# A change to a kernel

A Trainium2 kernel in Tile. Each change is traced through the code before it is run; then its result is given, and at the end why.

## The reference

~~~python
import jax, jax.numpy as jnp
from jax import lax
import numpy as np
D_MODEL = 1024
BATCH = 1
SEQ = 2048
DEPTH = 1
N_META = 16
ATT_HEAD_DIM = 128
ATT_HEADS = D_MODEL // ATT_HEAD_DIM
ATT_WIDTH = ATT_HEADS * ATT_HEAD_DIM
LRU_WIDTH = D_MODEL
LRU_BLOCK_DIM = 64
LRU_BLOCKS = LRU_WIDTH // LRU_BLOCK_DIM
MIX_WIDTH = ATT_WIDTH + LRU_WIDTH
IN_WIDTH = 4 * ATT_WIDTH + 2 * LRU_WIDTH
CONV_WIDTH = 4
LRU_C = 8.0
Q_BLOCK = 128
RMS_EPS = 1e-6
kernel_name = "hymba_stickbreak_rglru_hybrid"
def rmsnorm(x, g):
    xf = x.astype(jnp.float32)
    y = xf * lax.rsqrt(jnp.mean(xf * xf, axis=-1, keepdims=True) + RMS_EPS)
    return (y * g.astype(jnp.float32)).astype(x.dtype)
def stick_breaking_attention(q, k, v):
    B, T, _ = q.shape
    pad = Q_BLOCK - N_META
    Tp = T + pad
    nb = Tp // Q_BLOCK
    scale = 1.0 / np.sqrt(ATT_HEAD_DIM).astype(np.float32)
    def to_heads(t):
        t = jnp.pad(t.astype(jnp.float32), ((0, 0), (pad, 0), (0, 0)))
        return t.reshape(B, Tp, ATT_HEADS, ATT_HEAD_DIM).transpose(0, 2, 1, 3)
    qh, kh, vh = to_heads(q), to_heads(k), to_heads(v)
    q_blocks = qh.reshape(B, ATT_HEADS, nb, Q_BLOCK, ATT_HEAD_DIM).transpose(2, 0, 1, 3, 4)
    kpos = jnp.arange(Tp)
    def one_block(args):
        i, qi = args
        qpos = i * Q_BLOCK + jnp.arange(Q_BLOCK)
        mask = (kpos[None, :] < qpos[:, None]) & (kpos[None, :] >= pad)
        z = jnp.einsum('bhqd,bhkd->bhqk', qi, kh) * scale
        log_beta = jax.nn.log_sigmoid(z)
        log_1m = jnp.where(mask, log_beta - z, 0.0)
        suffix = lax.cumsum(log_1m, axis=3, reverse=True) - log_1m
        w = jnp.where(mask, jnp.exp(log_beta + suffix), 0.0)
        return jnp.einsum('bhqk,bhkd->bhqd', w, vh)
    o = lax.map(one_block, (jnp.arange(nb), q_blocks))
    o = o.transpose(1, 0, 3, 2, 4).reshape(B, Tp, ATT_WIDTH)[:, pad:]
    return o.astype(q.dtype)
def rglru_branch(x, conv_w, conv_b, gate_a_w, gate_a_b, gate_x_w, gate_x_b, lru_lambda):
    B, T, _ = x.shape
    xp = jnp.pad(x, ((0, 0), (CONV_WIDTH - 1, 0), (0, 0)))
    xc = conv_b + sum(xp[:, j:j + T] * conv_w[j] for j in range(CONV_WIDTH))
    xb = xc.reshape(B, T, LRU_BLOCKS, LRU_BLOCK_DIM)
    r = jax.nn.sigmoid(jnp.einsum('btni,nij->btnj', xb, gate_a_w).reshape(B, T, LRU_WIDTH) + gate_a_b)
    i = jax.nn.sigmoid(jnp.einsum('btni,nij->btnj', xb, gate_x_w).reshape(B, T, LRU_WIDTH) + gate_x_b)
    log_a = (LRU_C * r.astype(jnp.float32)) * jax.nn.log_sigmoid(lru_lambda.astype(jnp.float32))
    a = jnp.exp(log_a)
    b = jnp.sqrt(-jnp.expm1(2.0 * log_a)) * (i * xc).astype(jnp.float32)
    def combine(left, right):
        a1, b1 = left
        a2, b2 = right
        return a1 * a2, a2 * b1 + b2
    _, h = lax.associative_scan(combine, (a, b), axis=1)
    return h.astype(x.dtype)
def hybrid_layer(h, pre_g, post_g, w_in, w_out, att_out_g, lru_out_g, conv_w, conv_b,
                 gate_a_w, gate_a_b, gate_x_w, gate_x_b, lru_lambda):
    u = rmsnorm(h, pre_g)
    p = u @ w_in
    A = ATT_WIDTH
    q, k, v, g_att, x_lru, g_lru = jnp.split(p, [A, 2 * A, 3 * A, 4 * A, 4 * A + LRU_WIDTH], axis=-1)
    att = rmsnorm(stick_breaking_attention(q, k, v), att_out_g) * jax.nn.silu(g_att)
    lru = rglru_branch(x_lru, conv_w, conv_b, gate_a_w, gate_a_b, gate_x_w, gate_x_b, lru_lambda)
    lru = rmsnorm(lru, lru_out_g) * jax.nn.silu(g_lru)
    y = jnp.concatenate([att, lru], axis=-1) @ w_out
    return h + rmsnorm(y, post_g)
def setup_inputs(seed: int = 0) -> dict:
    key = jax.random.key(seed)
    ks = jax.random.split(key, 16)
    f32 = jnp.float32
    x = jax.random.normal(ks[0], (BATCH, SEQ, D_MODEL), f32)
    meta_tokens = jax.random.normal(ks[1], (N_META, D_MODEL), f32)
    pre_g = 1.0 + 0.02 * jax.random.normal(ks[2], (DEPTH, D_MODEL), f32)
    post_g = 1.0 + 0.02 * jax.random.normal(ks[3], (DEPTH, D_MODEL), f32)
    w_in = jax.random.normal(ks[4], (DEPTH, D_MODEL, IN_WIDTH), f32) * D_MODEL ** -0.5
    w_out = jax.random.normal(ks[5], (DEPTH, MIX_WIDTH, D_MODEL), f32) * MIX_WIDTH ** -0.5
    att_out_g = 1.0 + 0.02 * jax.random.normal(ks[6], (DEPTH, ATT_WIDTH), f32)
    lru_out_g = 1.0 + 0.02 * jax.random.normal(ks[7], (DEPTH, LRU_WIDTH), f32)
    conv_w = jax.random.normal(ks[8], (DEPTH, CONV_WIDTH, LRU_WIDTH), f32) * CONV_WIDTH ** -0.5
    conv_b = 0.1 * jax.random.normal(ks[9], (DEPTH, LRU_WIDTH), f32)
    gate_a_w = jax.random.normal(ks[10], (DEPTH, LRU_BLOCKS, LRU_BLOCK_DIM, LRU_BLOCK_DIM), f32) * LRU_BLOCK_DIM ** -0.5
    gate_a_b = 0.1 * jax.random.normal(ks[11], (DEPTH, LRU_WIDTH), f32)
    gate_x_w = jax.random.normal(ks[12], (DEPTH, LRU_BLOCKS, LRU_BLOCK_DIM, LRU_BLOCK_DIM), f32) * LRU_BLOCK_DIM ** -0.5
    gate_x_b = 0.1 * jax.random.normal(ks[13], (DEPTH, LRU_WIDTH), f32)
    a_c = jax.random.uniform(ks[14], (DEPTH, LRU_WIDTH), f32, 0.9, 0.999)
    a0 = a_c ** (1.0 / LRU_C)
    lru_lambda = jnp.log(a0) - jnp.log1p(-a0)
    return {"x": x, "meta_tokens": meta_tokens, "pre_g": pre_g, "post_g": post_g,
            "w_in": w_in, "w_out": w_out, "att_out_g": att_out_g, "lru_out_g": lru_out_g,
            "conv_w": conv_w, "conv_b": conv_b, "gate_a_w": gate_a_w, "gate_a_b": gate_a_b,
            "gate_x_w": gate_x_w, "gate_x_b": gate_x_b, "lru_lambda": lru_lambda}
def reference(x, meta_tokens, pre_g, post_g, w_in, w_out, att_out_g, lru_out_g, conv_w, conv_b,
              gate_a_w, gate_a_b, gate_x_w, gate_x_b, lru_lambda):
    B = x.shape[0]
    meta = jnp.broadcast_to(meta_tokens.astype(x.dtype)[None], (B, N_META, D_MODEL))
    h = jnp.concatenate([meta, x], axis=1)
    for l in range(DEPTH):
        h = hybrid_layer(h, pre_g[l], post_g[l], w_in[l], w_out[l], att_out_g[l], lru_out_g[l],
                         conv_w[l], conv_b[l], gate_a_w[l], gate_a_b[l], gate_x_w[l], gate_x_b[l],
                         lru_lambda[l])
    return h[:, N_META:]
_drawn_inputs = setup_inputs
def setup_inputs(seed=0):
    import zlib
    import numpy as np
    out = dict(_drawn_inputs(seed))
    spreads = {}
    factors = {'pre_g': 2.768,
     'post_g': 4.242,
     'att_out_g': 5.473,
     'lru_out_g': 5.939,
     'gate_a_b': 5.026,
     'gate_x_b': 3.06}
    for name, (base, spread) in spreads.items():
        noise = np.random.default_rng([zlib.crc32(name.encode()), seed]).standard_normal(out[name].shape)
        drawn = base * np.exp(spread * noise) if base else spread * noise
        out[name] = __import__('jax').numpy.asarray(drawn.astype(out[name].dtype))
    for name, factor in factors.items():
        out[name] = (out[name] * factor).astype(out[name].dtype)
    return out
~~~

## The kernel

This version passes the check below. Parts that the changes do not touch are left out, as marked.

~~~python
# ... lines 1 to 3 stand in the diff
from concourse import mybir
from concourse.masks import make_identity
F32 = mybir.dt.float32
F32R = mybir.dt.float32r
F16 = mybir.dt.float16
AF = mybir.ActivationFunctionType
ALU = mybir.AluOpType
AX = mybir.AxisListType
PSUM = bass.MemoryType.PSUM
DRAM = bass.MemoryType.DRAM
BF16 = mybir.dt.bfloat16
P = 128
D = 1024
KT = D // P
NM = 16
S = 2048
T = NM + S
H = 8
NQ = S // P
# ... lines 23 to 27 left out
VSC = 2.0 ** -21
WS = 16384.0
NB = 1 + 2 * NQ
CW, CB, GAB, GXB, LAM, LRG, ATG = 0, 32, 40, 48, 56, 64, 72
NPP = 80
# ... lines 33 to 41 left out
def segments(n):
    cols = NM + P * n
    m = -(-cols // 1024)
    base, extra = divmod(n, m)
    sizes = [base] * m
    for j in range(extra):
        sizes[m - 1 - j] += 1
    out, b = [], 0
    for j, s in enumerate(sizes):
        out.append((b, s, j == 0))
        b += s
    return out[::-1]
def hybrid_layer(nc, tc, I, out):
    import contextlib
    act, dve, pool, pe, sp = nc.scalar, nc.vector, nc.gpsimd, nc.tensor, nc.sync
# ... lines 57 to 59 left out
    dram = es.enter_context(tc.tile_pool(name="scratch", bufs=1, space=DRAM))
    al_d = [dram.tile([KT, P, 512], F32, name=f"al_d{g}") for g in range(4)]
    aa_d = [dram.tile([KT, P, 512], F32, name=f"aa_d{g}") for g in range(4)]
    yl_d = dram.tile([S, D], F32, name="yl_d")
    const = es.enter_context(tc.tile_pool(name="const", bufs=1))
    pp = const.tile([P, NPP], F32, name="pp")
# ... lines 66 to 70 left out
    nsp = const.tile([P, KT], F32, name="nsp")
    nsp_m = const.tile([P, KT], F32, name="nsp_m")
    nsp_m2 = const.tile([P, KT], F32, name="nsp_m2")
    rl = const.tile([P, NQ], F32, name="rl")
    ra = const.tile([P, NQ], F32, name="ra")
    acc_l = const.tile([P, S], F32, name="acc_l")
    acc_a = const.tile([P, S], F32, name="acc_a")
    prm = lambda base, j: pp[:, base + j:base + j + 1]
    kp = es.enter_context(tc.tile_pool(name="kqv", bufs=1))
    sg = es.enter_context(tc.tile_pool(name="seg", bufs=2))
    op = es.enter_context(tc.tile_pool(name="o", bufs=2))
    sm = es.enter_context(tc.tile_pool(name="small", bufs=4))
    psz = es.enter_context(tc.tile_pool(name="psz", bufs=2, space=PSUM))
    pso = es.enter_context(tc.tile_pool(name="pso", bufs=1, space=PSUM))
    p1 = contextlib.ExitStack()
    up = p1.enter_context(tc.tile_pool(name="u", bufs=1))
    wp = p1.enter_context(tc.tile_pool(name="w", bufs=2))
    st = p1.enter_context(tc.tile_pool(name="stage", bufs=4))
    p2 = contextlib.ExitStack()
    rp = p2.enter_context(tc.tile_pool(name="rows", bufs=4, side="right"))
    sl = p2.enter_context(tc.tile_pool(name="lstage", bufs=1, side="right"))
    psm = p1.enter_context(tc.tile_pool(name="psm", bufs=2, space=PSUM))
# ... lines 93 to 95 left out
    def frow():
        return sg.tile([P, 1040], F32, name="row", bufs=5)
    def row():
        return rp.tile([P, 1036], F32, name="lrow")
    def stage(tag):
        return (st if tag == "sa" else sl).tile([P, 512], F32, name=tag, bufs=2)
    def load_w(col, home=None, raw=None):
        if raw is None:
            raw = wp.tile([P, KT, P], F32, name="wraw", bufs=1)
        else:
            raw = raw[:, :D].rearrange("p (k c) -> p k c", k=KT)
        if home is None:
            wH = wp.tile([P, KT, P], F16, name="wH", bufs=3)
            wL = wp.tile([P, KT, P], F16, name="wL", bufs=3)
        else:
            wH, wL = (home.bitcast(F16)[:, x * D:(x + 1) * D].rearrange("p (k c) -> p k c", k=KT) for x in range(2))
        sp.dma_start(out=raw, in_=I["w_in"][col])
        m = sm.tile([P, 4], F32, name="wm", bufs=6)
# ... lines 114 to 119 stand in the diff
        dve.tensor_scalar(out=m[:, 1:2], in0=m[:, 1:2], scalar1=1e-30, scalar2=2.0 ** -W_EXP, op0=ALU.max, op1=ALU.mult)
        dve.tensor_scalar(out=m[:, 1:2].bitcast(I32), in0=m[:, 1:2].bitcast(I32), scalar1=0x7F800000, scalar2=None,
                          op0=ALU.bitwise_and)
        dve.reciprocal(out=m[:, 3:4], in_=m[:, 1:2])
# ... lines 124 to 131 stand in the diff
        for kt in range(KT):
            for a, b in ((wH, uH), (wH, uL), (wL, uH)):
# ... lines 134 to 140 stand in the diff
        return t
    def norm_tile(src, rows, t0):
        xt = frow()
        x2 = sg.tile([P, 1024], F32, name="w") if t0 // P % 2 else sg.tile([P, 1024], F32, name="wT", bufs=3)
        sp.dma_start(out=xt[:rows, :D], in_=src)
        ss = sm.tile([P, 1], F32, name="ss")
        act.activation(out=x2[:rows, :D], in_=xt[:rows, :D], func=AF.Square, accum_out=ss[:rows])
        act.activation(out=ss[:rows], in_=ss[:rows], func=AF.Sqrt, bias=eps[:rows], scale=1.0 / D)
        dve.reciprocal(out=ss[:rows], in_=ss[:rows])
        pool.tensor_tensor(out=xt[:rows, :D], in0=xt[:rows, :D], in1=pgt[:rows], op=ALU.mult)
        xh, xl = x2.bitcast(F16)[:, :D], x2.bitcast(F16)[:, D:2 * D]
# ... lines 152 to 154 left out
        if t0 < PE_T:
# ... lines 156 to 159 left out
            act.copy(out=uH[:, :, t0:t0 + rows], in_=z[:, 0, :, :rows])
            dve.tensor_copy(out=uL[:, :, t0:t0 + rows], in_=z[:, 1, :, :rows])
            return
        sp.dma_start_transpose(uH[:, :, t0:t0 + rows], xh[:rows])
        sp.dma_start_transpose(uL[:, :, t0:t0 + rows], xl[:rows])
    KV_CH = [(0, 144), (144, 384), (528, 512), (1040, 512), (1552, 512)]
    kqv = {}
# ... lines 167 to 187 stand in the diff
            kqv["vl"] = sm.tile([P, len(KV_CH)], F32, name="vl", bufs=2)
            kqv["vu"] = unscale(w, 1.0 / VSC)
        v = kqv["v"]
        c0, n = KV_CH[j]
        a = kp.tile([P, 1040], F32, name="va")
        if j == 0:
# ... lines 194 to 200 stand in the diff
        t = stage("sv").bitcast(F16).rearrange("p (x c) -> p x c", x=2)
        act.copy(out=t[:, 0, :n], in_=d)
        dve.tensor_tensor(out=t[:, 1, :n], in0=d, in1=t[:, 0, :n], op=ALU.subtract)
        o = 0
        if j == 0:
            tm = sm.tile([P, P], F16, name="tm", bufs=1)
            pool.memset(tm[:, 3 * NM:], 0.0)
            for x, y in enumerate((0, 0, 1)):
                dve.tensor_copy(out=tm[:, x * NM:(x + 1) * NM], in_=t[:, y, 0:NM])
            sp.dma_start_transpose(v[:, 0:1, :], tm)
            o = NM
        b0, nb = (c0 + o - NM) // P, (n - o) // P
        dve.tensor_scalar(out=kqv["vb"][:, b0:b0 + nb].unsqueeze(2),
                          in0=a[:, 1 + o:1 + n].rearrange("p (b c) -> p b c", c=P)[:, :, P - 1:P],
                          scalar1=kqv["vu"], scalar2=None, op0=ALU.mult)
        for x in range(2):
            sp.dma_start_transpose(v[:, 1 + x * NQ + b0:1 + x * NQ + b0 + nb, :], t[:, x, o:n])
    def z_scale(wq, wk):
# ... lines 219 to 274 stand in the diff
        dve.scalar_tensor_tensor(out=g[:, :n], in0=ps[:, :n], scalar=w, in1=g[:, :n], op0=ALU.mult, op1=ALU.mult)
        return g
    def att_out(h, g, o, vsc):
        cs = slice(g * 512, (g + 1) * 512)
        ot = op.tile([P, 512], F32, name="ot")
        for i in range(4):
            c = slice(i * P, (i + 1) * P)
            act.activation(out=ot[:, c], in_=o[:, c], func=AF.Identity, scale=vsc,
                           bias=kqv["vb"][:, 4 * g + i:4 * g + i + 1])
        sq = op.tile([P, 512], F32, name="sq", bufs=1)
        act.activation(out=sq, in_=ot, func=AF.Square)
        if h == 0:
            pool.tensor_scalar(out=acc_a[:, cs], in0=sq, scalar1=1.0, scalar2=0.0, op0=ALU.mult, op1=ALU.add)
        else:
            pool.tensor_tensor(out=acc_a[:, cs], in0=acc_a[:, cs], in1=sq, op=ALU.add)
# ... lines 290 to 301 stand in the diff
    X_CH = split_chunks(HT, 3)
    def decay():
        lam = pp[:, LAM:LAM + KT]
        y = sm.tile([P, KT], F32, name="y", bufs=1)
        s2 = sm.tile([P, KT], F32, name="s2", bufs=1)
        pol = sm.tile([P, KT], F32, name="pol", bufs=1)
        dve.scalar_tensor_tensor(out=y, in0=lam, scalar=-1.0, in1=lam, op0=ALU.mult, op1=ALU.min)
        act.activation(out=y, in_=y, func=AF.Exp)
        dve.tensor_scalar(out=s2, in0=y, scalar1=2.0, scalar2=None, op0=ALU.add)
# ... lines 311 to 320 left out
        dve.scalar_tensor_tensor(out=nsp, in0=pol, scalar=2.0, in1=y, op0=ALU.mult, op1=ALU.add)
        dve.tensor_scalar(out=nsp, in0=nsp, scalar1=8.0, scalar2=None, op0=ALU.mult)
        dve.tensor_scalar(out=nsp_m, in0=nsp, scalar1=-1.0, scalar2=None, op0=ALU.mult)
        dve.tensor_scalar(out=nsp_m2, in0=nsp, scalar1=-2.0, scalar2=None, op0=ALU.mult)
    def lru_gates_w(c):
        raw = sl.tile([P, 2, P], F32, name="graw", bufs=1)
        gH = sl.tile([P, 2, P], F32R, name="gH", bufs=1)
        gL = sl.tile([P, 2, P], F32R, name="gL", bufs=1)
        sp.dma_start(out=raw, in_=I["gates"][c])
# ... lines 330 to 336 stand in the diff
            if half == 0:
                pool.memset(xs[0][:, 0:3], 0.0)
# ... lines 339 to 400 stand in the diff
                n = min(512 - a, HT - o)
                dve.scalar_tensor_tensor(out=gt[:, a:a + n], in0=hs[half][:, o:o + n], scalar=prm(LRG, c),
                                         in1=gt[:, a:a + n], op0=ALU.mult, op1=ALU.mult)
                a += n
            sp.dma_start(out=al_d[g][c], in_=gt)
    def inv_rms(acc, i0, n, dst, home, pt):
        for g in range(i0, i0 + n, 4):
            b3 = home().bitcast(BF16)
            a = acc[:, g * P:g * P + 512]
            for x in range(3):
                part = b3[:, x * 512:(x + 1) * 512]
                act.copy(out=part, in_=a)
                if x < 2:
                    dve.tensor_tensor(out=a, in0=a, in1=part, op=ALU.subtract)
            for i in range(4):
                for x in range(3):
                    pe.matmul(out=pt[:, g + i:g + i + 1], lhsT=b3[:, x * 512 + i * P:x * 512 + (i + 1) * P], rhs=onesb[:, 0:1],
                              start=(x == 0), stop=(x == 2))
        s = slice(i0, i0 + n)
        act.activation(out=dst[:, s], in_=pt[:, s], func=AF.Sqrt, bias=eps, scale=1.0 / D)
        dve.reciprocal(out=dst[:, s], in_=dst[:, s])
    sp.dma_start(out=pp, in_=I["pp"])
# ... lines 423 to 427 left out
    sp.dma_start(out=pgt, in_=I["pre_g"])
    dve.tensor_reduce(out=gm[:, 0:1], in_=pgt, axis=AX.X, op=ALU.max, apply_absolute_value=True)
    dve.tensor_scalar(out=gm[:, 0:1], in0=gm[:, 0:1], scalar1=1e-15, scalar2=2.0 ** -U_EXP, op0=ALU.max, op1=ALU.mult)
    dve.tensor_scalar(out=ius.bitcast(I32), in0=gm[:, 0:1].bitcast(I32), scalar1=0x7F800000, scalar2=None,
                      op0=ALU.bitwise_and)
    dve.reciprocal(out=gm[:, 3:4], in_=ius)
    pool.tensor_scalar(out=pgt, in0=pgt, scalar1=gm[:, 3:4], scalar2=0.0, op0=ALU.mult, op1=ALU.add)
# ... lines 435 to 449 stand in the diff
    norm_tile(I["meta"], NM, 0)
    done, xdone, xs = 0, 0, []
    for j, (c0, n) in enumerate(KV_CH):
        while NM + P * done < c0 + n:
            norm_tile(I["x"][done * P:(done + 1) * P, :], P, NM + P * done)
            if done < 3:
                prefetch(row() if done == 2 else None, None if done == 2 else row())
            done += 1
        if j == 4:
            gw = lru_gates_w(0)
            hs = lru_mix(0, xs[:1], gw)
        if j == 0:
            wk = take("k0")
        elif j == 1:
            wv, wq, wx = take("v0"), take("q0"), take("xl0")
# ... lines 465 to 476 left out
    def load_wo(half, homes, c0=0, c1=KT):
        ws = []
        for c in range(c0, c1):
            raw = lw["ar"].tile([P, D], F32, name="araw")
            wH, wL = homes(c)
            sp.dma_start(out=raw, in_=I["w_out"][half * D + c * P:half * D + (c + 1) * P, :])
            act.copy(out=wH, in_=raw)
            dve.tensor_tensor(out=wL, in0=raw, in1=wH, op=ALU.subtract)
            ws.append((wH, wL))
        return ws
    lw = {}
    def load_early():
        lw["ar"] = es.enter_context(tc.tile_pool(name="ar", bufs=3, side="right"))
# ... lines 490 to 567 stand in the diff
    psy = es.enter_context(tc.tile_pool(name="psy", bufs=3, space=PSUM))
    def home_wo(c):
        pool = lw["wo"] if c < 2 else wo
        return tuple(pool.tile([P, D], F32R, name=f"wo{x}{c}") for x in "HL")
    def home_att(c):
        if c == 0:
            return tuple(kp.tile([P, D], F32R, name=n) for n in ("kH", "kL"))
        if c == 1:
            return tuple(kp.tile([P, D], F32R, name=n) for n in ("qH", "qL"))
# ... lines 577 to 582 left out
            return tuple(sg.tile([P, D], F32R, name="wT", bufs=3) for _ in range(2))
        return home_wo((8, 9, 0)[c - 5])
    def out_proj(src, tt, ws):
        raw = lw["ar"].tile([P, KT, P], F32, name="araw")
# ... lines 587 to 589 left out
        sp.dma_start(out=raw, in_=src[g][:, :, o * P:(o + 1) * P].rearrange("c p t -> p c t"))
        act.copy(out=aH, in_=raw)
        dve.tensor_tensor(out=aL, in0=raw, in1=aH, op=ALU.subtract)
        for half in range(2):
            ps = psy.tile([P, 512], F32, name="y")
            cs = slice(512 * half, 512 * half + 512)
            k = 0
            for c in range(KT):
                wH, wL = ws[c]
# ... lines 599 to 606 left out
        gt = op.tile([P, 512], F32, name="ot")
        for i in range(12 if g == 2 else 12, 4 * g + 4):
            attend(i, zs, o)
        ot = att_out(H - 1, g, o, vsc)
        att_gate(H - 1, g, None, None, ot, gt)
    for tt in range(NQ):
        for half, cs, ps in out_proj(al_d, tt, ws):
# ... lines 614 to 618 left out
    sp.dma_start(out=pg[:, :D], in_=I["post_g"])
    for tt in range(NQ):
        rs = slice(tt * P, (tt + 1) * P)
# ... lines 622 to 624 left out
        sp.dma_start(out=yl[:, :D], in_=yl_d[rs, :])
        sp.dma_start(out=xt[:, :D], in_=I["x"][rs, :])
        ss = sm.tile([P, 2], F32, name="ss")
        for half, cs, ps in out_proj(aa_d, tt, ws):
# ... lines 629 to 635 left out
        for half in range(2):
# ... lines 637 to 645 left out
    pp = np.concatenate([cw] + [col(f[n][0]) for n in ("conv_b", "gate_a_b", "gate_x_b", "lru_lambda",
                                                       "lru_out_g", "att_out_g")], axis=1)
    ga, gx = (f[n][0].reshape(KT, 2, 64, 64) for n in ("gate_a_w", "gate_x_w"))
    g = np.stack([np.concatenate([ga[:, 0], gx[:, 0]], axis=2), np.concatenate([gx[:, 1], ga[:, 1]], axis=2)], axis=2)
    gates = np.concatenate([g, g], axis=1)
# ... lines 651 to 675 left out
~~~

## The check

Each version is built for the chip and then run in the instruction-level simulator with its race detector on. The run must end, and the outputs must be finite and agree with the reference within bounds. A version can fail by a data race, a semaphore race, a deadlock, NaN or inf, wrong values, a read of memory that it has not written, or a refusal by the build. The simulator fills memory that was never written with NaN and refuses most reads of bytes that still belong to an earlier tile. Tile gives a tile its slot at its first write; tiles of one tag take their slots in the order in which the code first writes them, while other ready work may be reordered; a deadlock over slots is found when the kernel is built. The race detector takes semaphore waits and drains, with what follows from them, as order. Queue order serves between TensorE's matmuls and transposes, except in the row-tile case below; on another engine it does not order a compute instruction's write after an earlier compute instruction's read, whatever the distance. It also counts as data races, when nothing orders them, two engines on one PSUM bank and 32-partition quadrant, reads included; two matmuls from different row tiles of one tiling mode into one bank and quadrant; and two Pool instructions in which different Q7 cores both read or both write the same 16 partitions, the cores being counted from each operand's start partition. A wait on an engine's compute instruction covers its earlier compute instructions. Most reads of SBUF or PSUM bytes last written under another tensor's name are refused, padding included.

## Change 1, to the kernel above

~~~diff
--- before.py
+++ after.py
@@ -1,3 +1,4 @@
+import heapq
 import numpy as np
 import concourse.bass as bass
 import concourse.tile as tile
@@ -114,6 +115,7 @@
         dve.tensor_reduce(out=m[:, 0:1], in_=raw, axis=AX.XY, op=ALU.max, apply_absolute_value=True)
         dg = sm.tile([P, P], BF16, name="dg", bufs=1)
         dve.tensor_scalar(out=dg, in0=identb, scalar1=m[:, 0:1], scalar2=None, op0=ALU.mult)
+        yield
         ps = psm.tile([P, 512], F32, name="mm")
         pe.matmul(out=ps[:, :P], lhsT=onesb, rhs=dg, start=True, stop=True)
         dve.tensor_reduce(out=m[:, 1:2], in_=ps[:, :P], axis=AX.X, op=ALU.max)
@@ -124,8 +126,12 @@
         dve.tensor_scalar(out=m[:, 2:3], in0=m[:, 1:2], scalar1=ius, scalar2=None, op0=ALU.mult)
         act.activation(out=wH, in_=raw, func=AF.Copy, scale=m[:, 3:4])
         dve.scalar_tensor_tensor(out=wL, in0=raw, scalar=m[:, 3:4], in1=wH, op0=ALU.mult, op1=ALU.subtract)
-        return wH, wL, m[:, 2:3]
+        yield wH, wL, m[:, 2:3]
     def proj(w, c0, n):
+        for ps in proj_steps(w, c0, n):
+            pass
+        return ps
+    def proj_steps(w, c0, n):
         wH, wL, _ = w
         ps = psm.tile([P, 512], F32, name="mm")
         k = 0
@@ -134,7 +140,7 @@
                 pe.matmul(out=ps[:, :n], lhsT=a[:, kt, :], rhs=b[:, kt, c0:c0 + n],
                           start=(k == 0), stop=(k == 3 * KT - 1))
                 k += 1
-        return ps
+            yield ps
     def unscale(w, f):
         t = sm.tile([P, 1], F32, name="us", bufs=6)
         dve.tensor_scalar(out=t, in0=w[2], scalar1=f, scalar2=None, op0=ALU.mult)
@@ -167,21 +173,21 @@
     def pair(ps, n, hi, lo):
         act.activation(out=hi, in_=ps[:, :n], func=AF.Copy, scale=PSC)
         dve.scalar_tensor_tensor(out=lo, in0=ps[:, :n], scalar=PSC, in1=hi, op0=ALU.mult, op1=ALU.subtract)
-    def k_chunk(h, w, j):
+    def k_chunk(h, w, j, ps=None):
         if j == 0:
             kqv["kH"] = kp.tile([P, T], F16, name="kH")
             kqv["kL"] = kp.tile([P, T], F16, name="kL")
         c0, n = KV_CH[j]
-        pair(proj(w, c0, n), n, kqv["kH"][:, c0:c0 + n], kqv["kL"][:, c0:c0 + n])
-    def q_chunk(h, w, j):
+        pair(ps or proj(w, c0, n), n, kqv["kH"][:, c0:c0 + n], kqv["kL"][:, c0:c0 + n])
+    def q_chunk(h, w, j, ps=None):
         if j == 0:
             kqv["qH"] = kp.tile([P, S], F16, name="qH")
             kqv["qL"] = kp.tile([P, S], F16, name="qL")
         c0, n = KV_CH[j]
         if j == 0:
             c0, n = NM, n - NM
-        pair(proj(w, c0, n), n, kqv["qH"][:, c0 - NM:c0 - NM + n], kqv["qL"][:, c0 - NM:c0 - NM + n])
-    def v_chunk(h, w, j):
+        pair(ps or proj(w, c0, n), n, kqv["qH"][:, c0 - NM:c0 - NM + n], kqv["qL"][:, c0 - NM:c0 - NM + n])
+    def v_chunk(h, w, j, ps=None):
         if j == 0:
             kqv["v"] = kp.tile([P, NB, P], F16, name="v")
             kqv["vb"] = sm.tile([P, NQ], F32, name="vb", bufs=2)
@@ -194,7 +200,7 @@
             pool.memset(a[:, 0:1], 0.0)
         else:
             dve.tensor_copy(out=a[:, 0:1], in_=kqv["vl"][:, j - 1:j])
-        act.activation(out=a[:, 1:n + 1], in_=proj(w, c0, n)[:, :n], func=AF.Copy, scale=VSC)
+        act.activation(out=a[:, 1:n + 1], in_=(ps or proj(w, c0, n))[:, :n], func=AF.Copy, scale=VSC)
         dve.tensor_copy(out=kqv["vl"][:, j:j + 1], in_=a[:, n:n + 1])
         d = a[:, 520:520 + n]
         pool.tensor_tensor(out=d, in0=a[:, 0:n], in1=a[:, 1:n + 1], op=ALU.subtract)
@@ -219,56 +225,68 @@
         t = sm.tile([P, 1], F32, name="zs", bufs=2)
         dve.tensor_scalar(out=t, in0=wq[2], scalar1=wk[2], scalar2=-SCALE / PSC ** 2, op0=ALU.mult, op1=ALU.mult)
         return t
-    def attend(i, zs, o):
-        kH, kL, qH, qL, v = (kqv[n] for n in ("kH", "kL", "qH", "qL", "v"))
-        qs = slice(i * P, i * P + P)
-        ocol = slice((i % 4) * P, (i % 4) * P + P)
-        segs = segments(i + 1)
-        prev = None
-        for si, (b0, nb, meta) in enumerate(segs):
-            s0 = 0 if meta else NM + P * b0
-            m0 = NM if meta else 0
-            L = P * nb + m0
-            parts = 1 if L <= 512 else 2
-            n = L // parts
-            z = psz.tile([P, 2, 512], F32, name="z")
-            for a in range(parts):
-                c = slice(s0 + a * n, s0 + (a + 1) * n)
+    class Seg:
+        def __init__(self, i, si, b0, nb, meta, n):
+            self.i, self.si, self.b0, self.nb, self.meta, self.last = i, si, b0, nb, meta, si == n - 1
+            self.m0 = NM if meta else 0
+            self.s0 = 0 if meta else NM + P * b0
+            self.L = P * nb + self.m0
+        def scores(self):
+            kH, kL, qH, qL = (kqv[n] for n in ("kH", "kL", "qH", "qL"))
+            qs = slice(self.i * P, self.i * P + P)
+            self.parts = 1 if self.L <= 512 else 2
+            n = self.n = self.L // self.parts
+            self.z = z = psz.tile([P, 2, 512], F32, name="z")
+            for a in range(self.parts):
+                c = slice(self.s0 + a * n, self.s0 + (a + 1) * n)
                 for x, (l, r) in enumerate(((qH, kH), (qH, kL), (qL, kH))):
                     pe.matmul(out=z[:, a, :n], lhsT=l[:, qs], rhs=r[:, c], start=(x == 0), stop=(x == 2))
-            om = frow()
-            act.activation(out=om[:, :L].rearrange("p (a c) -> p a c", a=parts), in_=z[:, :parts, :n], func=AF.Sigmoid,
-                           scale=zs)
-            if si == 0:
+        def products(self, zs, prev):
+            L, nb, m0, om = self.L, self.nb, self.m0, frow()
+            act.activation(out=om[:, :L].rearrange("p (a c) -> p a c", a=self.parts), in_=self.z[:, :self.parts, :self.n],
+                           func=AF.Sigmoid, scale=zs)
+            if self.si == 0:
                 pool.affine_select(out=om[:, L - P:L], in_=om[:, L - P:L], pattern=[[-1, P]],
                                    compare_op=ALU.is_gt, fill=1.0, base=0, channel_multiplier=1)
             dve.tensor_tensor_scan(out=om[:, 0:L][:, ::-1], data0=om[:, 0:L][:, ::-1], data1=om[:, 0:L][:, ::-1],
-                                   initial=WS if si == 0 else prev, op0=ALU.mult, op1=ALU.bypass)
-            prev = om[:, 0:1]
-            nt = 2 * nb + (1 if meta else 0)
+                                   initial=WS if self.si == 0 else prev, op0=ALU.mult, op1=ALU.bypass)
+            nt = 2 * nb + (1 if self.meta else 0)
             w = sg.tile([P, 16 * P], F16, name="w", bufs=2)
-            r0 = P if meta else 0
+            r0 = P if self.meta else 0
             hi, lo = w[:, r0:r0 + nb * P], w[:, r0 + nb * P:r0 + 2 * nb * P]
-            if meta:
+            if self.meta:
                 pool.memset(w[:, 3 * NM:P], 0.0)
                 mv = w[:, 0:4 * NM].rearrange("p (x c) -> p x c", c=2 * NM)
                 act.copy(out=mv[:, :, 0:NM], in_=om[:, 0:NM].unsqueeze(1).broadcast_to([P, 2, NM]))
                 dve.tensor_tensor(out=w[:, NM:2 * NM], in0=om[:, 0:NM], in1=w[:, 0:NM], op=ALU.subtract)
             act.copy(out=hi, in_=om[:, m0:L])
             dve.tensor_tensor(out=lo, in0=om[:, m0:L], in1=hi, op=ALU.subtract)
-            wT = sg.tile([P, 16, P], F16, name="wT", bufs=3)
-            sp.dma_start_transpose(wT[:, :nt, :], w[:, :nt * P])
+            self.wT = sg.tile([P, 16, P], F16, name="wT", bufs=3)
+            sp.dma_start_transpose(self.wT[:, :nt, :], w[:, :nt * P])
+            self.t0 = nt - 2 * nb
+            return om[:, 0:1]
+        def output(self, o):
+            v, wT, nb, b0 = kqv["v"], self.wT, self.nb, self.b0
             prods = []
-            if meta:
+            if self.meta:
                 prods.append((v[:, 0, :], wT[:, 0, :]))
-            t0 = nt - 2 * nb
             for b in range(nb):
                 vH, vL = v[:, 1 + b0 + b, :], v[:, 1 + NQ + b0 + b, :]
-                tH, tL = wT[:, t0 + b, :], wT[:, t0 + nb + b, :]
+                tH, tL = wT[:, self.t0 + b, :], wT[:, self.t0 + nb + b, :]
                 prods += [(vH, tH), (vH, tL), (vL, tH)]
+            c = slice((self.i % 4) * P, (self.i % 4) * P + P)
             for x, (l, r) in enumerate(prods):
-                pe.matmul(out=o[:, ocol], lhsT=l, rhs=r, start=(si == 0 and x == 0),
-                          stop=(si == len(segs) - 1 and x == len(prods) - 1))
+                pe.matmul(out=o[:, c], lhsT=l, rhs=r, start=(self.si == 0 and x == 0),
+                          stop=(self.last and x == len(prods) - 1))
+    def tile_segs(i):
+        segs = segments(i + 1)
+        return [Seg(i, si, *t, len(segs)) for si, t in enumerate(segs)]
+    def attend(i, zs, o):
+        prev = None
+        for sg_ in tile_segs(i):
+            sg_.scores()
+            prev = sg_.products(zs, prev)
+            sg_.output(o)
     def silu(ps, n, w, tag):
         g = stage(tag)
         act.activation(out=g[:, :n], in_=ps[:, :n], func=AF.Sigmoid, scale=w)
@@ -290,12 +308,12 @@
         return ot
     def att_gate_early(h, g, w, us):
         sp.dma_start(out=aa_d[g][h], in_=silu(proj(w, NM + 512 * g, 512), 512, us, "sa"))
-    def att_gate(h, g, w, us, ot, gt=None):
+    def att_gate(h, g, w, us, ot, gt=None, ps=None):
         if w is None:
             gt = gt or stage("sa")
             sp.dma_start(out=gt, in_=aa_d[g][h])
         else:
-            gt = silu(proj(w, NM + 512 * g, 512), 512, us, "sa")
+            gt = silu(ps or proj(w, NM + 512 * g, 512), 512, us, "sa")
         dve.scalar_tensor_tensor(out=gt, in0=ot, scalar=prm(ATG, h), in1=gt, op0=ALU.mult, op1=ALU.mult)
         sp.dma_start(out=aa_d[g][h], in_=gt)
     HT = T // 2
@@ -330,7 +348,7 @@
         act.copy(out=gH, in_=raw)
         dve.tensor_tensor(out=gL, in0=raw, in1=gH, op=ALU.subtract)
         return gH, gL
-    def lru_x(c, m, w, us, xs):
+    def lru_x(c, m, w, us, xs, ps=None):
         half, j = divmod(m, 3)
         if j == 0:
             xs.append(row())
@@ -339,62 +357,80 @@
             else:
                 dve.tensor_copy(out=xs[1][:, 0:3], in_=xs[0][:, HT:HT + 3])
         a, n = X_CH[j]
-        ps = proj(w, half * HT + a, n)
+        ps = ps or proj(w, half * HT + a, n)
         act.activation(out=xs[half][:, 3 + a:3 + a + n], in_=ps[:, :n], func=AF.Copy, scale=us)
-    def lru_mix(c, xs, gw, left=None):
-        xcs, rs, ss = [], [], []
-        for xl in xs:
-            xc = row()
+    class Mix:
+        def __init__(self, c, xs, gw, left=None):
+            self.c, self.xs, self.gw, self.left, self.xcs, self.rs, self.cs = c, xs, gw, left, [], [], {}
+        def conv(self, m):
+            c, xl, xc = self.c, self.xs[m], row()
+            self.xcs.append(xc)
             dve.tensor_scalar(out=xc[:, :HT], in0=xl[:, 0:HT], scalar1=prm(CW, 4 * c), scalar2=prm(CB, c),
                               op0=ALU.mult, op1=ALU.add)
             for j in range(1, 4):
                 dve.scalar_tensor_tensor(out=xc[:, :HT], in0=xl[:, j:j + HT], scalar=prm(CW, 4 * c + j),
                                          in1=xc[:, :HT], op0=ALU.mult, op1=ALU.add)
-            R = frow()
-            for a, n in X_CH:
-                gH, gL = gw
-                for blk in range(2):
-                    own, oth = (slice(0, 64), slice(64, P))[::1 - 2 * blk]
-                    cs = sl.tile([P, X_CH[0][1]], F32R, name=f"cs{blk}", bufs=1)
-                    act.copy(out=cs[own, :n], in_=xc[own, a:a + n])
-                    dve.tensor_tensor(out=cs[oth, :n], in0=xc[own, a:a + n], in1=cs[own, :n], op=ALU.subtract)
-                    ps = psm.tile([P, 512], F32, name="gg", bufs=1)
-                    pe.matmul(out=ps[:, :n], lhsT=gH[:, blk, :], rhs=cs[:, :n], start=True, stop=False)
-                    pe.matmul(out=ps[:, :n], lhsT=gL[:, blk, :], rhs=cs[:, :n], start=False, stop=True)
-                    act.activation(out=R[own, a:a + n], in_=ps[own, :n], func=AF.Sigmoid, bias=pp[own, GAB + c:GAB + c + 1])
-                    act.activation(out=xl[own, a:a + n], in_=ps[oth, :n], func=AF.Sigmoid, bias=pp[oth, GXB + c:GXB + c + 1])
-            pool.tensor_tensor(out=xc[:, :HT], in0=xc[:, :HT], in1=xl[:, :HT], op=ALU.mult)
-            xcs.append(xc)
-            rs.append(R)
-        for R in rs:
-            s = frow()
-            act.activation(out=s[:, :HT], in_=R[:, :HT], func=AF.Tanh, scale=nsp[:, c:c + 1])
-            ss.append(s)
-        for xl, R, s in zip(xs, rs, ss):
-            act.activation(out=xl[:, :HT], in_=R[:, :HT], func=AF.Exp, scale=nsp_m[:, c:c + 1])
-            act.activation(out=R[:, :HT], in_=R[:, :HT], func=AF.Exp, scale=nsp_m2[:, c:c + 1])
-            dve.scalar_tensor_tensor(out=s[:, :HT], in0=R[:, :HT], scalar=1.0, in1=s[:, :HT], op0=ALU.add, op1=ALU.mult)
-        for s in ss:
-            act.activation(out=s[:, :HT], in_=s[:, :HT], func=AF.Sqrt)
-        for a_t, xc, s in zip(xs, xcs, ss):
-            half = 0 if left is None else 1
-            pool.tensor_tensor(out=xc[:, :HT], in0=xc[:, :HT], in1=s[:, :HT], op=ALU.mult)
-            init = left[:, HT - 1:HT] if half else 0.0
-            left = xc
-            dve.tensor_tensor_scan(out=xc[:, :HT], data0=a_t[:, :HT], data1=xc[:, :HT], initial=init,
-                                   op0=ALU.mult, op1=ALU.add)
-            act.activation(out=s[:, :HT], in_=xc[:, :HT], func=AF.Square)
-            lo = 0 if half else NM
-            dst = acc_l[:, half * HT + lo - NM:half * HT + HT - NM]
-            if c == 0:
-                pool.tensor_scalar(out=dst, in0=s[:, lo:HT], scalar1=1.0, scalar2=0.0, op0=ALU.mult, op1=ALU.add)
-            else:
-                pool.tensor_tensor(out=dst, in0=dst, in1=s[:, lo:HT], op=ALU.add)
-        return xcs
-    def lru_gate(c, w, us, hs):
-        for g in range(4):
+        def gate_in(self, m, k):
+            (a, n), blk = X_CH[k // 2], k % 2
+            own, oth = (slice(0, 64), slice(64, P))[::1 - 2 * blk]
+            xc = self.xcs[m]
+            self.cs[m, k] = cs = sl.tile([P, X_CH[0][1]], F32R, name=f"cs{blk}", bufs=1)
+            act.copy(out=cs[own, :n], in_=xc[own, a:a + n])
+            dve.tensor_tensor(out=cs[oth, :n], in0=xc[own, a:a + n], in1=cs[own, :n], op=ALU.subtract)
+        def gate_out(self, m, k):
+            (a, n), blk, c = X_CH[k // 2], k % 2, self.c
+            own, oth = (slice(0, 64), slice(64, P))[::1 - 2 * blk]
+            if k == 0:
+                self.rs.append(frow())
+            cs, R, xl = self.cs.pop((m, k)), self.rs[m], self.xs[m]
+            gH, gL = self.gw
+            ps = psm.tile([P, 512], F32, name="gg", bufs=1)
+            pe.matmul(out=ps[:, :n], lhsT=gH[:, blk, :], rhs=cs[:, :n], start=True, stop=False)
+            pe.matmul(out=ps[:, :n], lhsT=gL[:, blk, :], rhs=cs[:, :n], start=False, stop=True)
+            act.activation(out=R[own, a:a + n], in_=ps[own, :n], func=AF.Sigmoid, bias=pp[own, GAB + c:GAB + c + 1])
+            act.activation(out=xl[own, a:a + n], in_=ps[oth, :n], func=AF.Sigmoid, bias=pp[oth, GXB + c:GXB + c + 1])
+            if k == 5:
+                xc = self.xcs[m]
+                pool.tensor_tensor(out=xc[:, :HT], in0=xc[:, :HT], in1=xl[:, :HT], op=ALU.mult)
+        def ends(self):
+            c, ss, left = self.c, [], self.left
+            for R in self.rs:
+                s = frow()
+                act.activation(out=s[:, :HT], in_=R[:, :HT], func=AF.Tanh, scale=nsp[:, c:c + 1])
+                ss.append(s)
+            for xl, R, s in zip(self.xs, self.rs, ss):
+                act.activation(out=xl[:, :HT], in_=R[:, :HT], func=AF.Exp, scale=nsp_m[:, c:c + 1])
+                act.activation(out=R[:, :HT], in_=R[:, :HT], func=AF.Exp, scale=nsp_m2[:, c:c + 1])
+                dve.scalar_tensor_tensor(out=s[:, :HT], in0=R[:, :HT], scalar=1.0, in1=s[:, :HT], op0=ALU.add, op1=ALU.mult)
+            for s in ss:
+                act.activation(out=s[:, :HT], in_=s[:, :HT], func=AF.Sqrt)
+            for a_t, xc, s in zip(self.xs, self.xcs, ss):
+                half = 0 if left is None else 1
+                pool.tensor_tensor(out=xc[:, :HT], in0=xc[:, :HT], in1=s[:, :HT], op=ALU.mult)
+                init = left[:, HT - 1:HT] if half else 0.0
+                left = xc
+                dve.tensor_tensor_scan(out=xc[:, :HT], data0=a_t[:, :HT], data1=xc[:, :HT], initial=init,
+                                       op0=ALU.mult, op1=ALU.add)
+                act.activation(out=s[:, :HT], in_=xc[:, :HT], func=AF.Square)
+                lo = 0 if half else NM
+                dst = acc_l[:, half * HT + lo - NM:half * HT + HT - NM]
+                if c == 0:
+                    pool.tensor_scalar(out=dst, in0=s[:, lo:HT], scalar1=1.0, scalar2=0.0, op0=ALU.mult, op1=ALU.add)
+                else:
+                    pool.tensor_tensor(out=dst, in0=dst, in1=s[:, lo:HT], op=ALU.add)
+            return self.xcs
+    def lru_mix(c, xs, gw, left=None):
+        mix = Mix(c, xs, gw, left)
+        for m in range(len(xs)):
+            mix.conv(m)
+            for k in range(6):
+                mix.gate_in(m, k)
+                mix.gate_out(m, k)
+        return mix.ends()
+    def lru_gate(c, w, us, hs, gs=range(4), ps=None):
+        for g in gs:
             t0 = NM + 512 * g
-            gt = silu(proj(w, t0, 512), 512, us, "sl")
+            gt = silu(ps or proj(w, t0, 512), 512, us, "sl")
             a = 0
             while a < 512:
                 half, o = divmod(t0 + a, HT)
@@ -435,15 +471,26 @@
     ctile = {"q": 0, "k": 8, "v": 16, "ga": 24, "xl": 32, "gl": 40}
     order = ["k0", "v0", "q0", "xl0"]
     for h in range(H):
-        order += [f"gl{h}", f"ga{h}"][::1 if h else -1]
+        order += [f"{x}{h}" for x in ("gl", "ga")]
         if h + 1 < H:
-            order += [f"{x}{h + 1}" for x in ("xl", "k", "v", "q")]
+            order += [f"{x}{h + 1}" for x in ("xl", "k", "q", "v")]
+    order[4:7] = ["xl1", "ga0", "gl0"]
     loaded, cursor = {}, [0]
     def prefetch(home=None, raw=None):
         if cursor[0] < len(order):
             o = order[cursor[0]]
-            loaded[o] = load_w(ctile[o[:-1]] + int(o[-1]), home, raw)
             cursor[0] += 1
+            parts = load_w(ctile[o[:-1]] + int(o[-1]), home, raw)
+            next(parts)
+            loaded[o] = next(parts)
+    def prefetch_steps():
+        o = order[cursor[0]]
+        cursor[0] += 1
+        parts = load_w(ctile[o[:-1]] + int(o[-1]))
+        next(parts)
+        def rest():
+            loaded[o] = next(parts)
+        clk.at(LAG_W, rest)
     def take(name):
         return loaded.pop(name)
     prefetch()
@@ -490,78 +537,214 @@
         lw["wo"] = es.enter_context(tc.tile_pool(name="woe", bufs=1, side="right"))
         return load_wo(1, lambda c: tuple(lw["wo"].tile([P, D], F32R, name=f"wo{x}{c}") for x in "HL"), 0, 2)
     NJ = len(KV_CH)
-    def lru_first(c):
-        w = take(f"xl{c}")
-        us = unscale(w, 1.0)
-        prefetch()
-        xs = []
-        for m in range(6):
-            lru_x(c, m, w, us, xs)
-        return xs
+    class Clock:
+        def __init__(self):
+            self.t, self.todo, self.n = 0.0, [], 0
+        def at(self, dt, f):
+            heapq.heappush(self.todo, (self.t + dt, self.n, f))
+            self.n += 1
+        def run(self):
+            while self.todo and self.todo[0][0] <= self.t:
+                heapq.heappop(self.todo)[2]()
+        def flush(self):
+            while self.todo:
+                t, _, f = heapq.heappop(self.todo)
+                self.t = max(self.t, t)
+                f()
+    clk = Clock()
+    LAG_W = 14.0
+    def task(w, c0, n, after):
+        for ps in proj_steps(w, c0, n):
+            clk.t += 3 * n / 2400
+            yield
+        after(ps)
+    def call(f):
+        f()
+        return
+        yield
+    def mix_steps(mix, m, lag, gap, then=None):
+        mix.conv(m)
+        mix.gate_in(m, 0)
+        mix.gate_in(m, 1)
+        def out(k):
+            mix.gate_out(m, k)
+            clk.t += 0.3
+            if k + 2 < 6:
+                mix.gate_in(m, k + 2)
+            if k < 5:
+                clk.at(gap, lambda: out(k + 1))
+            elif then:
+                clk.at(gap, then)
+        clk.at(lag, lambda: out(0))
+    def weave(h, zs, vsc, fill, fill_us):
+        segs = [x for i in range(NQ) for x in tile_segs(i)]
+        cost = [3.1 * x.L / 1000 + 1.2 for x in segs]
+        pe_us = sum((3 * x.L + 3 * P * x.nb) / 2400 for x in segs)
+        pace = (fill_us + pe_us) / sum(cost)
+        due, nz, no, prev, o = clk.t, 0, 0, None, None
+        ready = []
+        while no < len(segs):
+            clk.run()
+            if no < nz and clk.t >= ready[no]:
+                x = segs[no]
+                if x.i % 4 == 0 and x.si == 0:
+                    o = pso.tile([P, 512], F32, name="o")
+                x.output(o)
+                clk.t += 3 * P * x.nb / 2400
+                no += 1
+                if x.i % 4 == 3 and x.last:
+                    ots[h, x.i // 4] = att_out(h, x.i // 4, o, vsc)
+                continue
+            if nz < len(segs) and clk.t >= due and nz - no < 4:
+                x = segs[nz]
+                x.scores()
+                prev = x.products(zs, prev if x.si else None)
+                clk.t += 3 * x.L / 2400
+                ready.append(clk.t + 8.0 + 0.0048 * x.L)
+                due = max(due, clk.t - 6.0) + pace * cost[nz]
+                nz += 1
+                continue
+            if fill and next(fill[0], 0) == 0:
+                fill.pop(0)
+            elif not fill:
+                t = [ready[no]] if no < nz else []
+                if nz < len(segs) and nz - no < 4:
+                    t.append(due)
+                if clk.todo:
+                    t.append(clk.todo[0][0])
+                clk.t = max(clk.t, min(t))
+    ots, nxt = {}, {}
+    def head_tasks(h):
+        c = h + 1
+        wv, wg, wl = (lambda: cur["v"]), (lambda: cur["ga"]), (lambda: cur["gl"])
+        def start(x, name):
+            def f():
+                cur[x] = take(name)
+                cur["u" + x] = unscale(cur[x], 1.0)
+            return call2(f)
+        def ga(g):
+            return late(lambda: task(cur["ga"], NM + 512 * g, 512,
+                                     lambda ps: gate_when(h, g, ps)))
+        def gl(g):
+            return late(lambda: task(cur["gl"], NM + 512 * g, 512,
+                                     lambda ps: lru_gate(h, None, cur["ugl"], cur["hs"], [g], ps)))
+        def xl(m):
+            half, j = divmod(m, 3)
+            a, n = X_CH[j]
+            return late(lambda: task(cur["xl"], half * HT + a, n,
+                                     lambda ps: lru_x(c, m, None, cur["uxl"], nxt["xs"], ps)))
+        def v(j):
+            return late(lambda: task(cur["v"], *KV_CH[j], lambda ps: v_chunk(h, cur["v"], j, ps)))
+        def conv(m):
+            def f():
+                if m == 0:
+                    nxt["mix"] = Mix(c, nxt["xs"], lru_gates_w(c))
+                    mix_steps(nxt["mix"], 0, 12.0, 4.0)
+            return call2(f)
+        f = []
+        if h:
+            f += [v(j) for j in range(NJ)]
+            f += [call2(prefetch_steps)]
+            f += [start("gl", f"gl{h}"), start("ga", f"ga{h}")]
+            f += [gl(0), gl(1), ga(0), gl(2), gl(3), call2(prefetch_steps), ga(1)]
+            f += [start("xl", f"xl{c}"), xl(0), xl(1), xl(2), ga(2), ga(3), call2(prefetch_steps)]
+            f += [conv(0), xl(3), xl(4), xl(5), call2(prefetch_steps)]
+        else:
+            f += [start("xl", "xl1"), xl(0), xl(1), start("ga", "ga0"), ga(0), xl(2), xl(3), ga(1), xl(4), xl(5),
+                  call2(prefetch_steps), start("gl", "gl0"), gl(0), gl(1), ga(2), ga(3), call2(prefetch_steps),
+                  gl(2), gl(3), call2(prefetch_steps), conv(0)]
+        return f
+    def call2(f):
+        def g():
+            f()
+            return
+            yield
+        return g()
+    def late(f):
+        yield from f()
+    def gate_when(h, g, ps):
+        gt = silu(ps, 512, cur["uga"], "sa")
+        def f():
+            if (h, g) not in ots:
+                clk.at(1.0, f)
+                return
+            ot = ots.pop((h, g))
+            dve.scalar_tensor_tensor(out=gt, in0=ot, scalar=prm(ATG, h), in1=gt, op0=ALU.mult, op1=ALU.mult)
+            sp.dma_start(out=aa_d[g][h], in_=gt)
+        f()
+    def between(h):
+        cur["k"] = take(f"k{h}")
+        mix = nxt["mix"]
+        done = []
+        def end():
+            cur["hs"] = mix.ends()
+            done.append(1)
+        def second():
+            if len(mix.rs) == 1 and not mix.cs:
+                mix_steps(mix, 1, 6.0, 2.6, end)
+            else:
+                clk.at(1.0, second)
+        clk.at(0.0, second)
+        f = [late(lambda j=j: task(cur["k"], *KV_CH[j], lambda ps: k_chunk(h, cur["k"], j, ps))) for j in range(NJ)]
+        f += [call2(lambda: cur.__setitem__("q", take(f"q{h}"))), call2(prefetch_steps)]
+        f += [late(lambda j=j: task(cur["q"], *KV_CH[j], lambda ps: q_chunk(h, cur["q"], j, ps))) for j in range(NJ)]
+        while f:
+            clk.run()
+            if next(f[0], 0) == 0:
+                f.pop(0)
+        prefetch_steps()
+        cur["v"] = take(f"v{h}")
     prefetch()
     prefetch()
-    for h in range(H):
-        if h:
-            hs = lru_mix(h, xs, lru_gates_w(h))
-        else:
-            hs += lru_mix(0, xs[1:], gw, hs[0])
-        if h:
-            wk = take(f"k{h}")
-            prefetch()
-            for j in range(NJ):
-                k_chunk(h, wk, j)
-            wv = take(f"v{h}")
-            prefetch()
-            for j in range(NJ):
-                v_chunk(h, wv, j)
-            wq = take(f"q{h}")
-            prefetch()
-            for j in range(NJ):
-                q_chunk(h, wq, j)
-        else:
-            wg = take("ga0")
-            prefetch()
-            for g in range(4):
-                att_gate_early(0, g, wg, unscale(wg, 1.0))
+    prefetch()
+    hs += lru_mix(0, xs[1:], gw, hs[0])
+    cur = {"v": wv, "k": wk, "q": wq, "hs": hs}
+    with tc.manual_schedule(engines={mybir.EngineType.PE}):
+        for h in range(H - 1):
+            if h:
+                between(h)
+            zs = z_scale(cur["q"], cur["k"])
+            vsc = unscale(cur["v"], 1.0 / (VSC * WS))
+            nxt["xs"] = []
+            fill = head_tasks(h)
+            weave(h, zs, vsc, fill, 82.0 if h else 61.5)
+            while fill:
+                clk.run()
+                if next(fill[0], 0) == 0:
+                    fill.pop(0)
+            if h == 0:
+                cur["v"] = None
+        between(H - 1)
+        clk.flush()
+    wv, wq, wk, hs = cur["v"], cur["q"], cur["k"], cur["hs"]
+    for h in (H - 1,):
+        for j in range(NJ):
+            v_chunk(h, wv, j)
         zs = z_scale(wq, wk)
         vsc = unscale(wv, 1.0 / (VSC * WS))
-        last = h == H - 1
+        last = True
         def gates():
             wl = take(f"gl{h}")
-            prefetch()
             lru_gate(h, wl, unscale(wl, 1.0), hs)
-            if h == 0:
-                return None, None
             wg = take(f"ga{h}")
-            usg = unscale(wg, 1.0)
-            prefetch()
-            return wg, usg
+            return wg, unscale(wg, 1.0)
         ots = []
-        for g in range(4):
+        for g in range(2):
             o = pso.tile([P, 512], F32, name="o")
             for i in range(4 * g, 4 * g + 4):
                 attend(i, zs, o)
             ots.append(att_out(h, g, o, vsc))
-            if g == 1:
-                wg, usg = gates()
-                if last:
-                    inv_rms(acc_l, 0, NQ, rl, row, psm.tile([P, 512], F32, name="mm"))
-                    break
-            if g:
-                att_gate(h, g - 1, wg, usg, ots[g - 1])
-        if last:
-            for g in range(2):
-                att_gate(h, g, wg, usg, ots[g])
-            p2.close()
-            early = load_early()
-            o = pso.tile([P, 512], F32, name="o")
-            for i in range(8, 12):
-                attend(i, zs, o)
-            for g in range(2, 4):
-                att_gate_early(h, g, wg, usg)
-        else:
-            att_gate(h, 3, wg, usg, ots[3])
-            xs = lru_first(h + 1)
+        wg, usg = gates()
+        inv_rms(acc_l, 0, NQ, rl, row, psm.tile([P, 512], F32, name="mm"))
+        for g in range(2):
+            att_gate(h, g, wg, usg, ots[g])
+        p2.close()
+        early = load_early()
+        o = pso.tile([P, 512], F32, name="o")
+        for i in range(8, 12):
+            attend(i, zs, o)
+        for g in range(2, 4):
+            att_gate_early(h, g, wg, usg)
     p1.close()
     wo = es.enter_context(tc.tile_pool(name="wo", bufs=1))
     at = es.enter_context(tc.tile_pool(name="a", bufs=2))
~~~

### Trace

1. Hunks in order.
 - `load_w` becomes a generator split at `yield`; tags `wraw` (1), `dg` (1), `mm`, `wH`/`wL` (3), `wm` (6).
 - `proj` wraps the generator `proj_steps`, which holds one `mm` bank over eight yields.
 - `k_chunk`, `q_chunk`, `v_chunk`, `att_gate`, `lru_x`, `lru_gate` take an optional ready-made `ps`.
 - `attend` becomes `Seg.scores/products/output`; tags `z` (2), `row` (5), `w` (2), `wT` (3).
 - `lru_mix` becomes class `Mix`; tags `lrow` (4), `row`, `cs0/cs1` (1), `gg` (1).
 - `order` changes; `prefetch_steps` is added.
 - The head loop becomes `Clock`, `weave`, `head_tasks`, `between` under `manual_schedule` for PE; head 7 keeps a plain loop.

2. Generators. `next(parts)` runs to the bare `yield`; the second `next` yields the tuple. `proj` returns the last `ps`, the same tile on all eight yields. Tasks yield None, and `next(fill[0], 0) == 0` holds only at exhaustion, so no step is lost. Matmul flags `start=(k == 0)` and `stop=(k == 3 * KT - 1)` still span 24 matmuls. Another `mm` user in between takes another PSUM tile, so `first_mm` of one group cannot clear the other's bits: the Trainium skill's PSUM page limits the clear to one bank.

3. Weight count. `order` has 4 + 7·6 + 2 = 48 names. Loads: 4 early, 3 before `lru_mix(0...)`, 3 in head 0, 6 for each of heads 1 to 6, 2 in `between(7)`: 48. `prefetch_steps` never indexes past the end. Are names loaded before `take`? For h = 1, `gl1` is begun after the k chunks and `ga1` at the end of `between`; its `rest` falls 14 µs later, while the v tasks alone take 2064·3·8/2400 = 20.6 µs before `start("ga", ...)`. Closed by that order.

4. `wH` with 3 slots at h = 1: k1, q1, v1 live; gl1 follows the last k task, ga1 the last q task, xl2 the last v task, k2 the last gl task, q2 the last ga task, v2 the last xl task. Each new load follows the last use of an old one. A second raw load before the earlier `rest` would only wait: the earlier `rest` does not depend on it and precedes it in PE order.

5. `row` with 5 slots. A mix holds R0, R1, then s0, s1 in `ends`; attention keeps one `prev`. If `ends` drifts into the next weave: 4 + 1 = 5. It fits. In products, R0, R1, prev and om make 4.

6. `lrow` with 4 slots. Head 0: `hs` two, xs two; `conv(0)` follows `gl(3)`, the last read of `hs`, by code order. Later heads: xs0, xc0, xs1, then xc1. It fits. `lru_x` with m = 3 copies `xs[0][:, HT:HT + 3]` after gating began; gating writes only columns below HT, so the copy is intact.

7. Is `cur["hs"]` set before `gl(0)`? Mix 0 needs about 12 + 5·4.3 = 33 µs, mix 1 about 23 µs. After weave 0's tail, `between` lasts 41 µs and v tasks 20.6 µs more before `gl(0)`. The sum puts `ends` only a few µs into weave 1. No stale `hs`.

8. Does `output` read v before it is written? `v(j)` now runs inside the weave, and `kqv["v"]` would be the old tile before `v(0)`. pace = (82 + 43.8)/86 = 1.46. Segment 0's output is due at about 8.9 µs; `v(0)` costs 1.44 µs, `v(1)` 3.84 µs, so both end by about 6 µs. Tile 4 needs blocks up to 4: scores near 13 µs, output near 24, `v(2)` done near 12 to 15. Tile 8's scores start at 29 µs and output later; the v tasks are finished around 31. Tile 15 is far behind that. The order holds.

9. PE order against `wT`. With `nz - no < 4`, the fourth segment's transpose waits for output 0. Scores of segment 3 need a `z` slot freed by segment 1's sigmoid, which does not need `wT`. Output 0 then follows on PE. No cycle.

10. `sa` and `ot`, two slots each. For h ≥ 1 ot0 is used near 55 µs, ot1 near 78; att_out of g = 2 comes near 89 and g = 3 near 139. `ga(3)`'s gate waits in `f` through `clk.at(1.0, f)` and runs by polling in `between`. No overflow.

11. New callers with a ready `ps`: does each product cover the columns its consumer expects? `k_chunk` uses `c0, n = KV_CH[j]` and the task computes `*KV_CH[j]`: equal. `v_chunk`: equal. `lru_x`: `half * HT + a, n` in both. `lru_gate`: `NM + 512 * g, 512` in both.

12. `q_chunk` differs. Its body has `if j == 0: c0, n = NM, n - NM`, so it wants tokens 16 to 143, 128 columns. The caller in `between` is `task(cur["q"], *KV_CH[j], lambda ps: q_chunk(h, cur["q"], j, ps))`; for j = 0 that projects c0 = 0, n = 144, so `ps` column t holds token t. Then `pair(ps or proj(w, c0, n), n, ...)` reads `ps[:, :128]`, tokens 0 to 127, into `qH[:, 0:128]`.

13. Does anything shift it back? `pair` uses `ps[:, :n]` with no offset; `Seg.scores` reads `qH[:, qs]` with `qs = slice(self.i * P, ...)`, column 0 meaning token 16. So in heads 1 to 7, query tile 0 uses the query of the token 16 places earlier; its first 16 rows use meta-token queries. Middle chunk j = 2: c0 = 528, n = 512, destination 512: correct. Last j = 4: 1552 to destination 1536: correct. Head 0's chunks are on lines left out.

14. Size of the error. 128 of 2048 rows have seven of eight heads scored with an unrelated query. The bytes are written and finite, so nothing earlier objects. The gain on `post_g` (4.242) amplifies the attention share of the output, so the difference is of the order of the signal in those rows.

15. Weighing. Slot orders, load counts and v timing close. The misaligned first query chunk is certain on every schedule and gives finite wrong outputs. A deadlock from the fixed PE order is the remaining rival but was not found. Forecast: wrong values.

Verdict before the run: it gives wrong values (chance of passing: 4 in 100).

### Result

The version gave wrong values.

~~~text
output 0 (1, 2048, 1024): relative error 1.693e-01 (under 2e-2 is asked for); farthest at (0, 77, 633): -13.75154972076416 for 0.7240251898765564
~~~

## Trying a fix

Step 12 found this fault. The farthest element of output 0, (0, 77, 633), lies in query tile 0, whose 128 rows that step names; 1.693e-01 is the overall error. The projection must begin at token NM, so the repair belongs to the caller in between, which computes it.

~~~diff
--- before.py
+++ after.py
@@ -688,5 +688,6 @@
         f = [late(lambda j=j: task(cur["k"], *KV_CH[j], lambda ps: k_chunk(h, cur["k"], j, ps))) for j in range(NJ)]
         f += [call2(lambda: cur.__setitem__("q", take(f"q{h}"))), call2(prefetch_steps)]
-        f += [late(lambda j=j: task(cur["q"], *KV_CH[j], lambda ps: q_chunk(h, cur["q"], j, ps))) for j in range(NJ)]
+        f += [late(lambda j=j: task(cur["q"], *(KV_CH[j] if j else (NM, P)), lambda ps: q_chunk(h, cur["q"], j, ps)))
+              for j in range(NJ)]
         while f:
             clk.run()
~~~

For j = 0 the task now projects 128 columns from token 16, so column 0 of ps matches column 0 of qH; the other four chunks keep their ranges. No tile, slot or wait is added. The clock advances 0.16 less per head, from 1.44 to 1.28, which could move one queued step in the order. The failing run ended without a refusal or a race, so a hidden second error in the values is the main risk. Chance of passing: 92 in 100.

The patched version passed the check.

The pass confirms the cure: chunk 0's product now starts at the token that `q_chunk` assumes. No order is added and nothing of the change is given up. `q_chunk` could instead have read a passed `ps` from column `NM`. The cause credits step 12 with naming "128 rows"; that step says "128 columns", and steps 13 and 14 name the tile and its rows. The patched version was not run on a chip.

## Why change 1 failed

The columns that a consumer reads from a ready `ps` must hold the tokens that its destination columns stand for. The rule comes from `q_chunk`, which adjusts `c0, n` before it uses them. Before the change its own `proj(w, c0, n)` ran after that adjustment, so product and destination always agreed. A chip would compute the same wrong scores, since the program itself names the wrong columns.

The trace in hindsight. The forecast before the run was right, by the real cause. Step 12 decided it, with step 13 excluding any later shift.

Step 8 is false in one number: "Tile 8's scores start at 29 µs". By `pace * cost`, tiles 0 to 6 end at (3.1·3.696 + 7·1.2)·1.464 = 29.1 µs, which is where tile 7 starts. Tile 7 has two segments, so tile 8 starts at (3.1·4.736 + 9·1.2)·1.464 = 37.3 µs. The order of `v` is safer than stated.

Step 10's times for `att_out`, 89 and 139 µs, are about 5 µs late. They count the lag from the end of the last segment's slot, while `due` is its start: (76.1 - 5.3) + 1.0 + 8.0 + 3.8 = 83.5 µs for g = 2, and about 133 µs for g = 3. The second `ot` is still used before that, near 78 µs, so the step's conclusion stands with less margin.

The failing version was built and ran to its end with a finite error, which settles the deadlock left open in step 15 and the slot doubts of steps 4 and 9 as far as building goes. Step 13 rightly left head 0's calls, on unprinted lines, open; the patched version passed without touching them.

To carry over. When a change lets a caller pass in a precomputed projection, compare the column range that the caller projects with the range that the consumer uses after its own first-chunk adjustments, for j = 0 in particular.
